# A change to a kernel

A Trainium2 kernel in Tile. Each change is traced through the code before it is run; then its result is given, and at the end why.

## The inputs

From the reference program:

~~~python
D_MODEL = 1024
BATCH = 1
SEQ = 512
DEPTH = 1
ML_HEADS = 4
ML_HEAD_DIM = 128
ML_WIDTH = ML_HEADS * ML_HEAD_DIM
ML_CHUNK = 128
CONV_WIDTH = 4
ATT_Q_HEADS = 8
ATT_KV_HEADS = 2
ATT_HEAD_DIM = 64
ATT_WIDTH = ATT_Q_HEADS * ATT_HEAD_DIM
ATT_KV_WIDTH = ATT_KV_HEADS * ATT_HEAD_DIM
WINDOW = 128
ROPE_THETA = 10000.0
D_MIX = ML_WIDTH + ATT_WIDTH
COL_SIZES = (2 * ML_WIDTH, ML_WIDTH, ML_WIDTH, ML_HEADS, ML_HEADS, ATT_WIDTH, ATT_KV_WIDTH, ATT_KV_WIDTH)
SPLIT_POINTS = tuple(sum(COL_SIZES[:i + 1]) for i in range(len(COL_SIZES) - 1))
D_IN_PROJ = sum(COL_SIZES)
N_GROUPS = 4
EXPERTS_PER_GROUP = 8
N_EXPERTS = N_GROUPS * EXPERTS_PER_GROUP
TOP_K_INNER = 2
D_EXPERT = 256
LN_EPS = 1e-5
ALPHA = (2.0 * DEPTH) ** 0.25
BETA = (8.0 * DEPTH) ** -0.25
kernel_name = "hymba_mlstm_swa_hiermoe_deepnorm"
~~~

The reference program's inputs, by name, type and shape:

~~~text
x: float32 [1, 512, 1024]
w_in: float32 [1, 1024, 2824]
conv_w: float32 [1, 4, 1024]
conv_b: float32 [1, 1024]
mlstm_gate_bias: float32 [1, 2, 4]
mlstm_norm_w: float32 [1, 512]
attn_sinks: float32 [1, 8]
w_out: float32 [1, 1024, 1024]
ln1_w: float32 [1, 1024]
ln1_b: float32 [1, 1024]
w_group_router: float32 [1, 1024, 4]
b_group_router: float32 [1, 4]
w_expert_router: float32 [1, 1024, 32]
b_expert_router: float32 [1, 32]
w_exp_gate: float32 [1, 32, 1024, 256]
w_exp_up: float32 [1, 32, 1024, 256]
w_exp_down: float32 [1, 32, 256, 1024]
ln2_w: float32 [1, 1024]
ln2_b: float32 [1, 1024]
~~~

## The kernel

This version passes the check below. Parts that the changes do not touch are left out, as marked.

~~~python
from itertools import chain
import numpy as np
import concourse.bass as bass
import concourse.tile as tile
from concourse import mybir
from concourse._compat import with_exitstack
from concourse.masks import make_identity
F32 = mybir.dt.float32
F32R = mybir.dt.float32r
BF16 = mybir.dt.bfloat16
F16 = mybir.dt.float16
I32 = mybir.dt.int32
U32 = mybir.dt.uint32
AF = mybir.ActivationFunctionType
OP = mybir.AluOpType
AX = mybir.AxisListType
ENG = mybir.EngineType
T = 512
DM = 1024
NCH = 4
P = 128
DIN = 2824
NE = 32
DE = 256
CAP = 64
NBLK = 48
ALPHA = 2.0 ** 0.25
EPS = 1e-5
BIG = 200000.0
SLOT = 1056
N0, NM, NF, NR = 10, 15, 4, 10
FRONT = {"xc", "rows", "kT", "zt", "conv", "og", "st", "x1"}
XPAIRS = 1
NV = 2
def ap_of(src, offset, dims):
    return bass.AP(tensor=src.tensor, offset=src.offset + offset, ap=dims)
@with_exitstack
def layer_kernel(ctx, tc, x, w_in, conv_w, conv_b, gate_bias, norm_w, sinks, w_out, ln1_w, ln1_b,
# ... lines 39 to 41 left out
    V, A, G, TE, SP = nc.vector, nc.scalar, nc.gpsimd, nc.tensor, nc.sync
    C = ctx.enter_context(tc.tile_pool(name="consts", bufs=1))
    W = ctx.enter_context(tc.tile_pool(name="small", bufs=2))
    PS = ctx.enter_context(tc.tile_pool(name="psum", bufs=1, space=bass.MemoryType.PSUM))
    DR = ctx.enter_context(tc.tile_pool(name="dram", bufs=1, space=bass.MemoryType.DRAM))
    ctx.enter_context(tc.manual_schedule(engines={ENG.SP}))
    pools = {}
    def open_pool(key, n, size, side):
        cm = tc.tile_pool(name=key, bufs=n, side=side, reuse_waits="tile")
        pools[key] = (cm, cm.__enter__(), size)
    def close_pool(key):
        pools.pop(key)[0].__exit__(None, None, None)
    def slot(name, dt=F32, pool=None):
        _, p_, n = pools[pool or ("front" if name in FRONT else "mix")]
        return p_.tile([P, n], dt, tag="s", name=name)
    free = []
    def open_ring(key, n, side):
        open_pool(key, n, DM, side)
        free.extend([key] * n)
    def rslot(name, dt=F32):
        key = free.pop(0)
        return slot(name, dt, key)[:, :DM], key
# ... lines 64 to 68 left out
    def bank(name, n=512, tag="m"):
        return PS.tile([P, n], F32, tag=tag, name=name, bufs={"m": 4, "t": 2, "pj": 2}[tag])
    def show(name, ap):
        if dbg is not None and name in dbg:
            SP.dma_start(dbg[name], ap)
# ... lines 74 to 76 left out
    yd = DR.tile([2 * T, DM], F32, name="yd")
    COLS = [(2048, 264), (2312, 256), (2568, 256)] + [(256 * i, 256) for i in range(8)]
    raws = {}
    def load_w(i):
        c0, n = COLS[i]
        r = []
        for h in range(2):
            t = slot("wraw", pool="wr")[:, :4 * n].rearrange("p (j n) -> p j n", j=4)
            SP.dma_start(t, ap_of(win, h * 512 * DIN + c0, [[DIN, P], [P * DIN, 4], [1, n]]))
            r.append(t)
        raws[i] = r
# ... lines 88 to 94 left out
    ident = C.tile([P, P], F32, name="ident")
    make_identity(nc, ident)
    def bload(t, src, n):
        G.dma_start(t, ap_of(src, 0, [[0, P], [1, n]]))
        return t
    gbias = bload(C.tile([P, 8], F32, name="gbias"), gate_bias, 8)
    def par(*steps):
        steps = list(steps)
        while steps:
            for g in list(steps):
                if next(g, True):
                    steps.remove(g)
    def split(hi, lo, src, eng=V):
        A.activation(hi, src, AF.Copy)
        eng.tensor_tensor(lo, src, hi, op=OP.subtract)
    def mm3(o, lh, ll, rh, rl, start, stop):
        TE.matmul(o, lh, rh, start=start, stop=False)
        TE.matmul(o, ll, rh, start=False, stop=False)
        TE.matmul(o, lh, rl, start=False, stop=stop)
    def rsqrt(o, v, n):
        G.tensor_scalar(o, v, EPS, None, op0=OP.add)
        G.tensor_tensor(o, o, mhalf[:, 0:n], op=OP.pow)
    def ln_apply(xin, st, w, b, xo):
        mv = W.tile([P, 2], F32, name="lnmv")
        V.bn_aggr(mv, st)
        rs = W.tile([P, 1], F32, name="lnrs")
        rsqrt(rs, mv[:, 1:2], 1)
        for h in range(2):
            hs = slice(h * 512, (h + 1) * 512)
            V.scalar_tensor_tensor(xin[:, hs], xin[:, hs], mv[:, 0:1], w[:, hs], op0=OP.subtract,
                                   op1=OP.mult)
            V.scalar_tensor_tensor(xo[:, hs], xin[:, hs], rs, b[:, hs], op0=OP.mult, op1=OP.add)
    xh = [slot("xh", F32R, "xt").rearrange("p (j n) -> p j n", j=2) for _ in range(4)]
    xl = [slot("xl", F32R, "xt").rearrange("p (j n) -> p j n", j=2) for _ in range(4)]
    def x_t(c):
        for g in range(2):
            p_ = bank("xt", tag="t").rearrange("p (j n) -> p j n", j=4)
            for j in range(4):
                k = g * 4 + j
                TE.transpose(p_[:, j], xc[c][:, k * P:(k + 1) * P], ident)
            for h in range(2):
                q = g * 2 + h
                split(xh[q][:, :, c * P:(c + 1) * P], xl[q][:, :, c * P:(c + 1) * P],
                      p_[:, 2 * h:2 * h + 2])
    ws = {}
    def split_w(i):
        raw = raws.pop(i)
        n = COLS[i][1]
        r = []
        for h in range(2):
            hi = slot("wh", F32R, "wr")[:, :4 * n].rearrange("p (j n) -> p j n", j=4)
            lo = slot("wl", F32R, "wr")[:, :4 * n].rearrange("p (j n) -> p j n", j=4)
            split(hi, lo, raw[h])
            r.append((hi, lo))
        ws[i] = r
    def xs_mm(o, i, c):
        for j in range(8):
            hi, lo = ws[i][j // 4]
            cs = slice(c * P, (c + 1) * P)
            mm3(o, xh[j // 2][:, j % 2, cs], xl[j // 2][:, j % 2, cs], hi[:, j % 4], lo[:, j % 4],
                j == 0, j == 7)
# ... lines 156 to 159 left out
    gates = C.tile([P, NCH, 8], F32, name="gates")
    def unit_att(i, c):
        n = COLS[i][1]
        off = [0, 264, 520][i]
        p_ = bank("pj", tag="pj")
        xs_mm(p_[:, :n], i, c)
        if i == 0:
# ... lines 167 to 169 left out
        elif i == 1:
            A.copy(tq[c][:, off:off + n], p_[:, :n])
        else:
            A.copy(tq[c][:, off:648], p_[:, :648 - off])
            A.copy(av[:, c], p_[:, 648 - off:n])
    qk = []
    def qk_of(m):
        return qk[m // 2][:, m % 2]
    def unit_qk(m):
        i, half = 3 + m // 2, m % 2
        if not half:
            qk.append(slot("qk")[:, :DM].rearrange("p (j n) -> p j n", j=2))
        p_ = bank("pj", tag="pj")
        for j in range(8):
            hi, lo = ws[i][j // 4]
# ... lines 185 to 188 left out
        acc, th = cv[:, 0:T], cv[:, T:2 * T]
        A.activation(acc, p_, AF.Identity, bias=cb[:, m:m + 1], scale=cw[:, 3, m:m + 1])
        for j in range(3):
            s = 3 - j
            V.scalar_tensor_tensor(acc[:, s:], p_[:, :T - s], cw[:, j, m:m + 1], acc[:, s:],
                                   op0=OP.mult, op1=OP.add)
        A.activation(th, acc, AF.Tanh, scale=0.5)
        V.scalar_tensor_tensor(qk_of(m), th, 1.0, acc, op0=OP.add, op1=OP.mult)
    va, og = [], []
    def unit_v(i, h):
        hf = i - 7
        if not hf:
            va.append(slot("va")[:, :2 * 516].rearrange("p (c h d) -> p c h d", c=2, h=4))
            V.memset(va[h][:, :, :, 128:129], 1.0)
        p_ = bank("pj", tag="pj").rearrange("p (c n) -> p c n", c=2)
        for a in range(2):
            xs_mm(p_[:, a], i, 2 * h + a)
        A.copy(va[h][:, :, 2 * hf:2 * hf + 2, 0:128], p_.rearrange("p c (h d) -> p c h d", h=2))
    def unit_o(i, h):
        hf = i - 9
        if not hf:
            og.append(slot("og")[:, :DM].rearrange("p (c n) -> p c n", c=2))
        hs = slice(hf * 256, (hf + 1) * 256)
        p_ = bank("pj", tag="pj").rearrange("p (c n) -> p c n", c=2)
        for a in range(2):
            xs_mm(p_[:, a], i, 2 * h + a)
        A.activation(og[h][:, :, hs], p_, AF.Tanh, scale=0.5)
        V.scalar_tensor_tensor(og[h][:, :, hs], og[h][:, :, hs], 1.0,
                               nw[:, None, hs].to_broadcast([P, 2, 256]), op0=OP.add, op1=OP.mult)
    kT = slot("kT")[:, :DM].rearrange("p (v n) -> p v n", v=2)
    attT = []
# ... lines 220 to 242 left out
    def att_t(c):
        s = rq[c]
        if c % 2 == 0:
            attT.append(slot("attT")[:, :DM].rearrange("p (c g n) -> p c g n", c=2, g=4))
        p_ = bank("qt", tag="t").rearrange("p (j n) -> p j n", j=4)
        for j in range(4):
            TE.transpose(p_[:, j], s[:, j * P:(j + 1) * P], ident)
        A.copy(attT[c // 2][:, c % 2], p_)
        p2 = bank("kt", tag="t").rearrange("p (j n) -> p j n", j=4)
        for v in range(2):
            TE.transpose(p2[:, v], s[:, 512 + v * P:512 + (v + 1) * P], ident)
        A.copy(kT[:, :, c * P:(c + 1) * P], p2[:, 0:2])
    def att_s(c, v):
        if v == 0:
            pr[c] = slot("pr")[:, :DM].rearrange("p (h n) -> p h n", h=8)
            den[c] = W.tile([P, 5, 8], F32, name="den")
# ... lines 259 to 261 left out
        for a in range(2):
            for b in range(2):
                h = 4 * v + 2 * a + b
                rows = slice(64 * b, 64 * b + 64)
                o = pe[b][:, a] if c else pe[b][:, a, 1]
                TE.matmul(o, attT[c // 2][rows, c % 2, h // 2], kT[rows, v, k0:(c + 1) * P], start=True, stop=True)
        smv = sm.rearrange("p (a b) n -> p b a n", b=2)
        for b in range(2):
            if c:
                A.copy(smv[:, b], pe[b][:, :, 0])
            else:
                G.memset(smv[:, b], -1e30)
        for b in range(2):
            V.copy_predicated(smv[:, b], ktri[:, None].to_broadcast([P, 2, P]), pe[b][:, :, 1])
        d = den[c]
        hs = slice(4 * v, 4 * v + 4)
# ... lines 278 to 281 left out
        for h in range(4 * v, 4 * v + 4):
            A.activation(pr[c][:, h], pr[c][:, h], AF.Exp, bias=d[:, 2, h:h + 1], scale=0.125,
                         accum_out=d[:, 4, h:h + 1])
        A.activation(d[:, 3, hs], d[:, 3, hs], AF.Exp)
        V.tensor_add(d[:, 4, hs], d[:, 4, hs], d[:, 3, hs])
        V.reciprocal(d[:, 4, hs], d[:, 4, hs])
        for h in range(4 * v, 4 * v + 4):
            A.activation(pr[c][:, h], pr[c][:, h], AF.Copy, scale=d[:, 4, h:h + 1])
    pT = {}
    def att_p(c, v):
        p_ = bank("pt", tag="t").rearrange("p (h n) -> p h n", h=4)
        for h in range(4):
            TE.transpose(p_[:, h], pr[c][:, 4 * v + h], ident)
        t = slot("pT")[:, :DM].rearrange("p (t h n) -> p t h n", t=2, h=4)
        pT[c, v] = t
        V.tensor_mul(t[:, 1], p_, triu[:, None].to_broadcast([P, 4, P]))
        if c:
            V.tensor_mul(t[:, 0], p_, kprev[:, None].to_broadcast([P, 4, P]))
    def att_o(c):
        p_ = bank("av")
        for t in ((0, 1) if c else (1,)):
            for v in range(2):
                TE.matmul(p_[64 * v:64 * v + 64], av[:, c - 1 + t, 64 * v:64 * v + 64],
                          pT[c, v][:, t].rearrange("p h n -> p (h n)"),
                          start=(t == 0 or c == 0), stop=(t == 1))
        A.copy(attT[c // 2][:, c % 2], p_.rearrange("p (g n) -> p g n", g=4))
# ... lines 308 to 313 left out
    mcol = C.tile([P, 4], F32, name="mcol")
    tok = C.tile([P, 4, NCH, 4], F32, name="tok")
    dec = C.tile([P, NCH, 4], F32, name="dec")
    V.memset(mcol, 0.0)
    def gates_lf():
        f = gates[:, :, 4:8]
        u = W.tile([P, NCH, 4], F32, name="glf")
        V.scalar_tensor_tensor(u, f, -1.0, f, op0=OP.mult, op1=OP.min)
        A.activation(u, u, AF.Exp)
        A.activation(u, u, AF.Ln, bias=1.0)
        V.scalar_tensor_tensor(lfp[:, :, 0:4], f, 0.0, u, op0=OP.min, op1=OP.subtract)
        V.tensor_copy(ip[:, :, 0:4], gates[:, :, 0:4])
    def gates_rows():
        l2 = lfp.rearrange("p c h -> p (c h)")
        p_ = bank("gr", tag="t")
        TE.matmul(p_[:, 0:P], l2, triu, start=True, stop=True)
        TE.matmul(p_[:, P:2 * P], ip.rearrange("p c h -> p (c h)"), ident, start=True, stop=False)
        TE.matmul(p_[:, P:2 * P], l2, ntriu, start=False, stop=True)
        ab, ta = row[0], row[1]
        V.tensor_copy(ab, p_[:, 0:P])
# ... lines 334 to 336 left out
        for c in range(NCH - 1):
            r = slice(32 * c, 32 * c + 4)
            V.scalar_tensor_tensor(mcol[32 * c + 32:32 * c + 36, 0:1], cm[r, P - 1:P], mcol[r, 0:1],
                                   ab[r, P - 1:P], op0=OP.max, op1=OP.add)
        V.tensor_scalar(cm, cm, mcol[:, 0:1], None, op0=OP.max)
        V.tensor_scalar(mcol[:, 1:2], cm[:, P - 1:P], -1.0, None, op0=OP.mult)
        V.tensor_tensor(ab, ab, cm, op=OP.add)
        A.activation(row[3], cm, AF.Exp, bias=mcol[:, 0:1], scale=-1.0)
        A.activation(row[4], ab, AF.Exp, scale=-1.0)
        A.activation(row[5], ta, AF.Exp, bias=mcol[:, 1:2])
        A.activation(mcol[:, 2:3], mcol[:, 0:1], AF.Exp, bias=mcol[:, 1:2])
        V.tensor_scalar(cm, cm, -1.0, None, op0=OP.mult)
    def gates_tok():
        p_ = bank("gt", tag="t").rearrange("p (q n) -> p q n", q=4)
        for q, r in enumerate((1, 3, 4, 5)):
            TE.transpose(p_[:, q], row[r], ident)
        V.tensor_copy(tok, p_.rearrange("p q (c h) -> p q c h", c=NCH)[:, :, :, 0:4])
        V.tensor_scalar(tok[:, 3], tok[:, 3], 0.25 * 128.0 ** -0.5, None, op0=OP.mult)
        p2 = bank("gd", tag="t")
        TE.matmul(p2[:, 0:P], mcol[:, 2:3].to_broadcast([P, P]), ident, start=True, stop=True)
        V.tensor_copy(dec, p2[:, 0:P].rearrange("p (c h) -> p c h", c=NCH)[:, :, 0:4])
    st = {}
    hml = {}
    def ml_w(c):
        p_ = bank("mw").rearrange("p (h n) -> p h n", h=4)
        TE.matmul(p_, identb, negm[:, None].to_broadcast([P, 4, P]), start=True, stop=False)
        for h in range(4):
            r = 32 * c + h
            TE.matmul(p_[:, h], ident[:, r:r + 1].to_broadcast([P, P]), row[2], start=False, stop=h == 3)
        st[c] = slot("st")[:, :DM].rearrange("p (t h n) -> p t h n", t=2, h=4)
        for h in range(4):
            A.activation(st[c][:, 0, h], p_[:, h], AF.Exp, bias=tok[:, 0, c, h:h + 1])
    def ml_s(c):
        p_ = bank("ms").rearrange("p (h n) -> p h n", h=4)
        cs = slice(c * P, (c + 1) * P)
        for h in range(4):
            TE.matmul(p_[:, h], qk_of(4 + h)[:, cs], qk_of(h)[:, cs], start=True, stop=True)
        V.scalar_tensor_tensor(st[c][:, 0], p_, 0.25 * 128.0 ** -0.5, st[c][:, 0], op0=OP.mult,
                               op1=OP.mult)
        if c < NCH - 1:
            p2 = bank("mk", tag="t").rearrange("p (h n) -> p h n", h=4)
            for h in range(4):
                TE.transpose(p2[:, h], qk_of(4 + h)[:, cs], ident)
            for h in range(4):
                A.activation(st[c][:, 1, h], p2[:, h], AF.Copy, scale=tok[:, 3, c, h:h + 1])
    def ml_n(c):
        cs = slice(c * P, (c + 1) * P)
# ... lines 384 to 388 left out
        sm = W.tile([P, 4, 4], F32, name="mls")
        for g in range(2):
            pi = bank("ni")[:, 0:258].rearrange("p (h d) -> p h d", h=2)
            for a in range(2):
                h = 2 * g + a
                TE.matmul(pi[:, a], st[c][:, 0, h], vc[:, h], start=True, stop=True)
            if c:
                pc = bank("nc")[:, 0:258].rearrange("p (h d) -> p h d", h=2)
                for a in range(2):
                    h = 2 * g + a
                    TE.matmul(pc[:, a], qk_of(h)[:, cs], cst[:, h], start=True, stop=True)
                for a in range(2):
                    h = 2 * g + a
                    A.activation(num[:, h], pc[:, a], AF.Copy, scale=tok[:, 1, c, h:h + 1])
                V.tensor_add(num[:, 2 * g:2 * g + 2], num[:, 2 * g:2 * g + 2], pi)
            else:
                A.copy(num[:, 2 * g:2 * g + 2], pi)
        V.scalar_tensor_tensor(sm[:, 0], num[:, :, 128], -1.0, num[:, :, 128], op0=OP.mult, op1=OP.max)
# ... lines 407 to 409 left out
        bs = W.tile([P, 4, 6], F32, name="mlb")
        mv = W.tile([P, 4, 2], F32, name="mlmv")
# ... lines 412 to 418 left out
    def ml_g(c):
        hc = hml[c // 2][:, c % 2].rearrange("p h d -> p (h d)")
        V.tensor_mul(hc, hc, og[c // 2][:, c % 2])
    def ml_c(c):
        vc = va[c // 2][:, c % 2]
        for g in range(2):
            pu = bank("nu")[:, 0:258].rearrange("p (h d) -> p h d", h=2)
            for a in range(2):
                h = 2 * g + a
                TE.matmul(pu[:, a], st[c][:, 1, h], vc[:, h], start=True, stop=True)
            for a in range(2):
                h = 2 * g + a
                if c:
                    V.scalar_tensor_tensor(cst[:, h], cst[:, h], dec[:, c, h:h + 1], pu[:, a],
                                           op0=OP.mult, op1=OP.add)
                else:
                    V.tensor_copy(cst[:, h], pu[:, a])
    def part(e, i):
        src = (w_gate, w_up, w_down)[i // 2][0]
        a = src[e] if isinstance(e, int) else src[bass.ds(e, 1)].rearrange("o k n -> (o k) n")
        a = a.rearrange("(p j) n -> p j n", p=P)
        return a[:, i - 4] if i >= 4 else a[:, 4 * (i % 2):4 * (i % 2) + 4]
    def load_part(e, i):
        t, key = rslot("we")
        keys.append(key)
        if i < 4:
            t = t.rearrange("p (j n) -> p j n", j=4)
        SP.dma_start(t, part(e, i))
        return t
    keys = []
    def release(p, down):
        free.extend(keys[12 * p + 8:12 * p + 12] if down else keys[12 * p:12 * p + 8])
    loads = [(p, i, b) for p in range(16) for i in range(6) for b in range(2)]
    pairs = {p: ([], []) for p in range(16)}
    def prefetch(n):
        while loads and n > 0:
            p, i, b = loads.pop(0)
            pairs[p][b].append(load_part(2 * p + b, i))
            n -= 1
    def load_pair(es):
        r = ([], [])
        for i in range(6):
            for b in range(2):
                r[b].append(load_part(es[b], i))
        return r
    def need(i):
        if i not in raws:
            load_w(i)
        split_w(i)
    with tc.manual_schedule(engines={ENG.PE, ENG.DVE, ENG.Activation}):
        x_t(0)
        need(0)
# ... lines 471 to 475 left out
    identb = C.tile([P, P], BF16, name="identb")
    G.tensor_copy(identb, ident)
    onesb = C.tile([P, P], BF16, name="onesb")
    G.memset(onesb, 1.0)
    def tri(name, mult, op, dt=F32, val=1.0, fill=0.0):
        t = C.tile([P, P], F32, name=name) if dt == F32 else W.tile([P, P], F32, name="trif", bufs=1)
        G.memset(t, val)
        G.affine_select(t, t, pattern=[[mult, P]], compare_op=op, fill=fill, base=0,
                        channel_multiplier=-mult)
        if dt == F32:
            return t
        u = C.tile([P, P], dt, name=name)
        G.tensor_copy(u, t)
        return u
    sink = bload(C.tile([P, 8], F32, name="sink"), sinks, 8)
# ... lines 491 to 495 left out
    cw = C.tile([P, 4, 8], F32, name="cw")
    for j in range(4):
        G.dma_start(cw[:, j], ap_of(conv_w, j * DM, [[1, P], [P, 8]]))
    cb = C.tile([P, 8], F32, name="cb")
# ... lines 500 to 504 left out
    ntriu = C.tile([P, P], F32, name="ntriu")
    G.tensor_scalar(ntriu, triu, -1.0, None, op0=OP.mult)
    kprev = C.tile([P, P], F32, name="kprev")
    G.tensor_scalar(kprev, triu, -1.0, 1.0, op0=OP.mult, op1=OP.add)
    nw = bload(csn[:, 512:1024], norm_w, 512)
    G.tensor_scalar(nw, nw, 0.5, None, op0=OP.mult)
    rw = C.tile([P, 8, 36], F32, name="rw")
    G.dma_start(rw[:, :, 0:4], ap_of(w_gr, 0, [[4, P], [4 * P, 8], [1, 4]]))
    G.dma_start(rw[:, :, 4:36], ap_of(w_er, 0, [[32, P], [32 * P, 8], [1, 32]]))
    rb = C.tile([P, 36], F32, name="rb")
    G.dma_start(rb[:, 0:4], ap_of(b_gr, 0, [[0, P], [1, 4]]))
    G.dma_start(rb[:, 4:36], ap_of(b_er, 0, [[0, P], [1, 32]]))
    mhalf = C.tile([P, 4], F32, name="mhalf")
    G.memset(mhalf, -0.5)
    iot = C.tile([P, 2 * P], F32, name="iot")
    G.iota(iot, pattern=[[1, 2 * P]], base=0, channel_multiplier=0, allow_small_or_imprecise_dtypes=True)
    iot64 = C.tile([P, 7], F32, name="iot64")
    G.iota(iot64, pattern=[[64, 7]], base=64, channel_multiplier=0, allow_small_or_imprecise_dtypes=True)
    destc = C.tile([P, NCH, 2], F32, name="destc")
    G.iota(destc, pattern=[[P, NCH], [T, 2]], base=1, channel_multiplier=1,
           allow_small_or_imprecise_dtypes=True)
    zt = slot("zt")[:, :DM]
    G.memset(zt, 0.0)
# ... lines 528 to 554 left out
    for u, (i, f, a) in enumerate(units):
        if 3 <= u < 11:
            SP.dma_start(yd[(u - 3) * P:(u - 2) * P], zt)
        if i not in ws:
            need(i)
        f(*a)
        for t in fill.pop(u, []):
            t[0](*t[1:])
    assert not fill
    prefetch(N0)
    wo = w_out[0]
    wos = {}
    def load_wo(kt):
        t = slot("wo", pool="wr")[:, :DM]
        if kt < 4:
            SP.dma_start(t, wo[kt * P:(kt + 1) * P])
        else:
            for v in range(2):
                SP.dma_start(t[64 * v:64 * v + 64], ap_of(wo, (512 + v * 256 + (kt - 4) * 64) * DM,
                                                          [[DM, 64], [1, DM]]))
        pool = "wr" if kt >= 4 else "xt"
        hi = slot("woh", F32R, pool)[:, :DM]
        lo = slot("wol", F32R, pool)[:, :DM]
        split(hi, lo, t, V if kt >= 4 else G)
        wos[kt] = (hi, lo)
    x1, x1h, x1l, amh, mlm, pys = [], [], [], {}, {}, {}
    def pair_of(d, c, name):
        if c // 2 not in d:
            d[c // 2] = [slot(name, F32R)[:, :DM].rearrange("p (c k n) -> p c k n", c=2, k=4)
                         for _ in range(2)]
        return [t[:, c % 2] for t in d[c // 2]]
    def att_split(c):
        hi, lo = pair_of(amh, c, "ams")
        split(hi, lo, attT[c // 2][:, c % 2])
    def ml_split(c):
        p_ = bank("mt", tag="t").rearrange("p (h n) -> p h n", h=4)
        for h in range(4):
            TE.transpose(p_[:, h], hml[c // 2][:, c % 2, h], ident)
        hi, lo = pair_of(mlm, c, "mls")
        split(hi, lo, p_)
    def out_mm(c, att, halves=(0, 1)):
        hi, lo = pair_of(amh if att else mlm, c, "")
        if att:
            pys[c] = [bank("py", tag="pj" if c == 2 else "m") for _ in range(2)]
        for h in halves:
            hs = slice(h * 512, (h + 1) * 512)
            for k in range(4):
                wh, wl = wos[4 * att + k]
                mm3(pys[c][h], hi[:, k], lo[:, k], wh[:, hs], wl[:, hs], bool(att) and k == 0,
                    not att and k == 3)
    def vec(name, src, t=None):
        t = slot(name)[:, :DM] if t is None else t
        SP.dma_start(t, ap_of(src, 0, [[0, P], [1, DM]]))
        return t
    ohs = C.tile([P, NCH, NE], BF16, name="ohs")
    rsc = slot("rsc")
    oh = rsc[:, 768:1024].rearrange("p (c k e) -> p c k e", c=NCH, k=2)
    rank = C.tile([P, NCH, 2], F32, name="rank")
    idf = C.tile([P, NCH, 2], F32, name="idf")
    cola = C.tile([P, NCH, 2], F32, name="cola")
    cwt = C.tile([P, NCH, 2], F32, name="cwt")
    gl8s = [C.tile([P, 8], F32, name=f"gl8{i}") for i in range(NCH)]
# ... lines 617 to 619 left out
    def norm_a(c, halves=(0, 1)):
        xc_ = x1[c]
        if c not in n1:
            n1[c] = (W.tile([P, 2, 6], F32, name="lnst"), W.tile([P, 4], F32, name="lnmv"))
        s6, mv = n1[c]
        for h in halves:
            hs = slice(h * 512, (h + 1) * 512)
            V.scalar_tensor_tensor(xc_[:, hs], xc_[:, hs], ALPHA, pys[c][h], op0=OP.mult, op1=OP.add)
            V.bn_stats(s6[:, h], xc_[:, hs])
        if 1 in halves:
            V.bn_aggr(mv[:, 0:2], s6)
            rsqrt(mv[:, 2:3], mv[:, 1:2], 1)
    def norm_b(c):
# ... lines 633 to 636 left out
        for h in range(2):
            hs = slice(h * 512, (h + 1) * 512)
            if c < NV:
                A.activation(xc_[:, hs], xc_[:, hs], AF.Identity, bias=mv[:, 3:4], scale=mv[:, 2:3])
                G.tensor_mul(xc_[:, hs], xc_[:, hs], l1w[:, hs])
                G.tensor_add(xc_[:, hs], xc_[:, hs], l1b[:, hs])
            else:
                V.scalar_tensor_tensor(xc_[:, hs], xc_[:, hs], mv[:, 0:1], l1w[:, hs], op0=OP.subtract,
                                       op1=OP.mult)
                yield
                V.scalar_tensor_tensor(xc_[:, hs], xc_[:, hs], mv[:, 2:3], l1b[:, hs], op0=OP.mult,
                                       op1=OP.add)
                yield
        show(f"x1{c}", xc_)
    def x1_split(c):
        v = x1[c].rearrange("p (q j) -> p j q", j=8)
        x1h.append(slot("x1h", F32R)[:, :DM].rearrange("p (j q) -> p j q", j=8))
        x1l.append(slot("x1l", F32R)[:, :DM].rearrange("p (j q) -> p j q", j=8))
        split(x1h[c], x1l[c], v, G)
    xts = {}
    def route_t(c):
        xt = slot("x1T")[:, :DM].rearrange("p (j n) -> p j n", j=8)
        xts[c] = xt
        for g in range(2):
            p_ = bank("rt", tag="t").rearrange("p (j n) -> p j n", j=4)
            for j in range(4):
                k = 4 * g + j
                TE.transpose(p_[:, j], x1[c][:, k * P:(k + 1) * P], ident)
            A.copy(xt[:, 4 * g:4 * g + 4], p_)
    pls = {}
    def route_m(c):
        pls[c] = bank("lg")
        for j in range(8):
            TE.matmul(pls[c][:, 0:36], xts[c][:, j], rw[:, j], start=j == 0, stop=j == 7)
    rds = {}
    def route_d(c):
        lg = W.tile([P, 36], F32, name="lg", bufs=4)
# ... lines 674 to 678 left out
        gm = W.tile([P, 8], F32, name="gm", bufs=4)
        gi = W.tile([P, 8], U32, name="gi")
# ... lines 681 to 684 left out
        r = W.tile([P, 12], F32, name="rr", bufs=4)
        V.tensor_copy(r[:, 3:4], gi[:, 0:1])
        yield
        og_ = W.tile([P, 4], F32, name="ohg")
# ... lines 689 to 693 left out
        ev = W.tile([P, 8], F32, name="ev", bufs=4)
        ix = W.tile([P, 8], U32, name="ix")
# ... lines 696 to 707 left out
    def route_w(c):
# ... lines 709 to 711 left out
        ex = W.tile([P, 4], F32, name="rex")
# ... lines 713 to 717 left out
        yield
        V.tensor_scalar(r[:, 9:10], r[:, 8:9], 1.0, None, op0=OP.add)
        yield
        V.reciprocal(r[:, 9:10], r[:, 9:10])
# ... lines 722 to 728 left out
    def route_r(c):
        pk = bank("rk")
        TE.matmul(pk[:, 0:NE], stril, ohs[:, c], start=True, stop=c == 0)
        for b in range(c):
            TE.matmul(pk[:, 0:NE], onesb, ohs[:, b], start=False, stop=b == c - 1)
        t2 = W.tile([P, 2, NE], F32, name="rkt")
        V.tensor_mul(t2, oh[:, c], pk[:, None, 0:NE].to_broadcast([P, 2, NE]))
        yield
        V.tensor_reduce(rank[:, c], t2, axis=AX.X, op=OP.add)
        yield
        V.scalar_tensor_tensor(cola[:, c], idf[:, c], float(CAP), rank[:, c], op0=OP.mult, op1=OP.add)
        yield
        u = W.tile([P, 2], F32, name="over")
# ... lines 742 to 745 left out
    def hot_tiles():
        return slot("ohr", F32R)[:, :DM].rearrange("p (c s) -> p c s", c=NCH)
    def hot(o, c, col):
        V.tensor_scalar(o[:, c], iot, col[:, 0:1], None, op0=OP.is_equal)
        yield
        V.scalar_tensor_tensor(o[:, c], iot, col[:, 1:2], o[:, c].bitcast(F32), op0=OP.is_equal, op1=OP.add)
        yield
    def pick(p_, j2, o, c, g, n=2):
        for s, w in enumerate((x1h, x1l)):
            TE.matmul(p_[:, j2, 0:P * n], w[c][:, 2 * g + j2], o[:, c, 0:P * n], start=c == 0 and s == 0 and j2 == 0,
                      stop=c == NCH - 1 and s == 1 and j2 == 1)
    def pick_out(xs, p_, g, n=2):
        d = xs[g // 2][:, 2 * (g % 2):2 * (g % 2) + 2, 0:P * n]
        if g % 2:
            V.tensor_copy(d, p_[:, :, 0:P * n])
        else:
            A.copy(d, p_[:, :, 0:P * n])
    def xs_tiles():
        return [slot("xs")[:, :DM].rearrange("p (j n) -> p j n", j=4) for _ in range(2)]
    def hots(p):
        o, steps = hots_of(p)
        par(steps)
        return o
    def hots_of(p):
        ts = hot_tiles()
        def steps():
            t = W.tile([P, 8], F32, name="pcol")
            V.tensor_scalar(t, cola.rearrange("p c k -> p (c k)") if p < 16 else q[:, 6], -float(P * p),
                            None, op0=OP.add)
            yield
            for c in range(NCH):
                yield from hot(ts, c, t[:, 2 * c:2 * c + 2])
        return ts, steps()
    def pairs_x(o, n):
        xs = xs_tiles()
        for g in range(4):
            p_ = bank("xp", tag="t").rearrange("p (j n) -> p j n", j=2)
            for j in range(2):
                for c in range(NCH):
                    pick(p_, j, o, c, g, n)
            pick_out(xs, p_, g, n)
        return xs
    oh0 = None
    def first_hot(c):
        nonlocal oh0
        if c == 0:
            oh0 = hot_tiles()
        return hot(oh0, c, cola[:, c])
    xp0 = []
    def first_pick(c):
        if c == 0:
            xp0.extend(bank("xp", tag=t).rearrange("p (j n) -> p j n", j=2) for t in ("pj", "pj", "m", "m"))
        for g in range(4):
            for j in range(2):
                pick(xp0[g], j, oh0, c, g)
    NP = 16 + XPAIRS
    def pair_gu(xs, b, wa, wb):
        pg = bank("pg")
        for u in range(2):
            for j in range(8):
                for ab, w in enumerate((wa, wb)):
                    TE.matmul(pg[64 * ab:64 * ab + 64, 256 * u:256 * u + 256],
                              xs[j // 4][:, j % 4, P * b + 64 * ab:P * b + 64 * ab + 64], w[2 * u + j // 4][:, j % 4],
                              start=j == 0, stop=j == 7)
        return pg
    def pair_h(pg):
        h = W.tile([P, DE], F32, name="hid")
        A.activation(h, pg[:, 0:256], AF.Silu)
        V.tensor_mul(h, h, pg[:, 256:512])
        return h
    def dn_t(h):
        ph = bank("ph", tag="t")[:, 0:256].rearrange("p (j n) -> p j n", j=2)
        hv = h.rearrange("p (q j) -> p j q", j=2)
        for j in range(2):
            TE.transpose(ph[:, j], hv[:, j], ident)
        ht = W.tile([P, DE], F32, name="ht").rearrange("p (j n) -> p j n", j=2)
        V.tensor_copy(ht, ph)
        return ht
    def dn_mm(ht, wt):
        py = [bank("yo"), bank("yo")]
        for j in range(2):
            for ab in range(2):
                w = wt(ab, 4 + j)
                for u in range(2):
                    TE.matmul(py[u][64 * ab:64 * ab + 64], ht[:, j, 64 * ab:64 * ab + 64],
                              w[:, 512 * u:512 * u + 512], start=j == 0, stop=j == 1)
        return py
    def put(ys, si):
        G.indirect_dma_start(out=yd[:, :], out_offset=bass.IndirectOffsetOnAxis(ap=si, axis=0),
                             in_=ys, in_offset=None, bounds_check=2 * T - 1, oob_is_err=False)
    def scaled(py, cs, ys=None):
        ys = slot("ys")[:, :DM] if ys is None else ys
        A.activation(ys[:, 0:512], py[0], AF.Copy, scale=cs)
        V.tensor_scalar(ys[:, 512:1024], py[1], cs, None, op0=OP.mult)
        return ys
    def finish(py, si, cs, ys=None):
        put(scaled(py, cs, ys), si)
    def held(*w):
        return lambda ab, i: w[ab][i]
    q = C.tile([P, 7, 8], F32, name="slq")
    rk8 = rank.rearrange("p c k -> p (c k)")
    id8 = idf.rearrange("p c k -> p (c k)")
    idxs = C.tile([P, NBLK // 2], I32, name="idxs")
    eid = C.tile([1, 16], I32, name="eid")
    more = C.tile([1, 2], I32, name="more")
    xcn = C.tile([NE, 10], F32, name="xcn")
    xi = C.tile([P, NE], F32, name="xi")
    xb = C.tile([P, NE], F32, name="xb")
    tv = C.tile([P, 2, NBLK // 2], F32, name="tv")
    cws = C.tile([P, NBLK // 2], F32, name="cws")
    tabs = []
    def slots_a():
        pn = bank("cnt")
        for c in range(NCH):
            TE.matmul(pn[0:NE, 0:1], ohs[:, c], onesb[:, 0:1], start=c == 0, stop=c == NCH - 1)
        V.tensor_copy(xcn[:, 8:9], pn[0:NE, 0:1])
        yield
        V.tensor_scalar(xcn[:, 0:7], iot64[0:NE], xcn[:, 8:9], None, op0=OP.is_lt)
        yield
        V.tensor_reduce(xcn[:, 9:10], xcn[:, 0:7], axis=AX.X, op=OP.add)
        yield
    def slots_b():
# ... lines 868 to 872 left out
        xcb = xcn[:, 9:10].to_broadcast([NE, P])
        TE.matmul(px[:, 0:NE], xcb, triu[0:NE, 0:NE], start=True, stop=True)
        V.tensor_copy(xi, px[:, 0:NE])
        yield
        TE.matmul(px[:, 64:64 + NE], xcb, ident[0:NE, 0:NE], start=True, stop=True)
        V.tensor_sub(xb, xi, px[:, 64:64 + NE])
        yield
# ... lines 880 to 882 left out
        yield
        V.tensor_reduce(q[:, 0], tmp, axis=AX.X, op=OP.add)
        yield
        V.tensor_tensor(tmp[:, :, 0:7], rk8[:, :, None].to_broadcast([P, 8, 7]),
                        iot64[:, None].to_broadcast([P, 8, 7]), op=OP.is_ge)
        yield
        V.tensor_reduce(q[:, 1], tmp[:, :, 0:7], axis=AX.X, op=OP.add)
        yield
        V.scalar_tensor_tensor(q[:, 2], q[:, 1], -64.0, rk8, op0=OP.mult, op1=OP.add)
        yield
        V.scalar_tensor_tensor(q[:, 3], q[:, 1], 31.0, q[:, 0], op0=OP.add, op1=OP.add)
        yield
        V.tensor_sub(q[:, 3], q[:, 3], id8)
# ... lines 896 to 901 left out
        yield
        V.scalar_tensor_tensor(q[:, 6], q[:, 3], float(CAP), q[:, 2], op0=OP.mult, op1=OP.add)
        yield
        V.tensor_tensor(ohr, iot[:, None, 0:CAP].to_broadcast([P, 8, CAP]),
# ... lines 906 to 913 left out
    def slots_c():
# ... lines 915 to 923 left out
        V.tensor_scalar(tv[:, 1], tv[:, 0], 0.0, BIG, op0=OP.is_equal, op1=OP.mult)
        V.scalar_tensor_tensor(tv[:, 1], tv[:, 0], -1.0, tv[:, 1], op0=OP.add, op1=OP.add)
        V.tensor_copy(idxs, tv[:, 1])
        ecm = rsc[0:1, 256:768].rearrange("p (a e) -> p a e", a=16)
        V.tensor_tensor(ecm, xi[0:1, None].to_broadcast([1, 16, NE]),
                        iot[0:1, 0:16, None].to_broadcast([1, 16, NE]), op=OP.is_le)
        ef = C.tile([1, 20], F32, name="ef")
        V.tensor_reduce(ef[:, 0:16], ecm, axis=AX.X, op=OP.add)
        V.tensor_scalar(eid, ef[:, 0:16], float(NE - 1), None, op0=OP.min)
        V.tensor_scalar(ef[:, 16:17], xi[0:1, NE - 1:NE], 0.5, 0.25, op0=OP.mult, op1=OP.add)
        V.tensor_copy(more[:, 0:1], ef[:, 16:17])
        V.tensor_scalar(more[:, 1:2], xi[0:1, NE - 1:NE], 2.0 * XPAIRS + 0.5, None, op0=OP.is_gt)
# ... lines 936 to 942 left out
    for c in range(NCH):
        x1.append(slot("x1")[:, :DM])
        G.tensor_copy(x1[c][:, 0:1], attT[1][:, 1, 0, 0:1])
        SP.dma_start(x1[c], x2[c * P:(c + 1) * P])
    l1w, l1b = vec("l1w", ln1_w), vec("l1b", ln1_b)
    for h in range(2):
        show(f"att{h}", attT[h].rearrange("p c g n -> p (c g n)"))
# ... lines 950 to 965 left out
    prefetch(NR)
    xs = xs_tiles()
    with tc.manual_schedule(engines={ENG.PE, ENG.DVE, ENG.Pool}):
        route_t(0)
        out_mm(2, 0)
# ... lines 971 to 998 left out
        for g in range(4):
            pick_out(xs, xp0[g], g)
        par(slots_a())
        pg = pair_gu(xs, 0, *pairs[0])
        hn, steps = hots_of(2)
        par(slots_b(), *[route_w(c) for c in range(NCH)], steps)
        hs01 = [pair_h(pg)]
        hs01.append(pair_h(pair_gu(xs, 1, *pairs[1])))
        slots_c()
    close_pool("front")
    close_pool("xt")
    open_ring("ring2", 8 + NF, "right")
    prefetch(8 + NF)
    for n, t in (("idxs", idxs), ("eid", eid), ("cwt", cwt), ("idf", idf), ("rank", rank)):
        show(n, t)
    tokc = C.tile([P, 4], F32, name="tokc")
    for k in range(2):
        t, d = tokc[:, 2 * k:2 * k + 1], tv[:, 0, 15 + k:16 + k]
        V.tensor_scalar(t, d, T + 0.5, -float(T), op0=OP.is_gt, op1=OP.mult)
        V.scalar_tensor_tensor(t, d, -1.0, t, op0=OP.add, op1=OP.add)
        V.tensor_scalar(tokc[:, 2 * k + 1:2 * k + 2], t, -2.0 * P, None, op0=OP.add)
    ys01 = [scaled(dn_mm(dn_t(hs01[p]), held(*pairs[p])), cws[:, p:p + 1]) for p in range(2)]
    xs = pairs_x(hn, 2)
    for d in range(2):
        for p in range(2):
            release(p, d > 0)
    prefetch(24)
    hn = hots(4)
    for p in range(2):
        put(ys01[p], idxs[:, p:p + 1])
    prev = None
    for p in range(2, 16):
        release(p, False)
        if p > 2:
            release(p - 1, True)
        if p + 2 < 16:
            while loads and free:
                prefetch(1)
        elif p == 14:
            pairs[16] = load_pair([SP.value_load(eid[0:1, k:k + 1], min_val=0, max_val=NE - 1)
                                   for k in range(2)])
        wa, wb = pairs.pop(p)
        h = pair_h(pair_gu(xs, p % 2, wa, wb))
        if prev:
            ht = dn_t(prev[0])
        if p % 2:
            xs = pairs_x(hn, min(2, NP - p - 1))
            if p + 3 < NP:
                hn = hots(p + 3)
        if prev:
            finish(dn_mm(ht, held(*prev[1:])), idxs[:, p - 1:p], cws[:, p - 1:p])
        prev = (h, wa, wb)
    release(15, False)
    release(15, True)
    def base(c):
        z = rslot("xa")[0]
        G.tensor_add(z.rearrange("p (q j) -> p j q", j=8), x1h[c].bitcast(F32), x1l[c].bitcast(F32))
        return z
    def tail_loads():
        ya = []
        for c in range(NCH):
            ya.append([rslot("ya")[0] for _ in range(2)])
            for k in range(2):
                SP.dma_start(ya[c][k], yd[k * T + c * P:k * T + (c + 1) * P])
        return ya
    def halves(f):
        for h in range(2):
            f(h, slice(h * 512, (h + 1) * 512))
    def add_y(z, y):
        halves(lambda h, hs: V.scalar_tensor_tensor(z[:, hs], z[:, hs], ALPHA, y[0][:, hs], op0=OP.mult, op1=OP.add))
        halves(lambda h, hs: V.tensor_add(z[:, hs], z[:, hs], y[1][:, hs]))
    zb = {}
    def comb_z(c, z):
        zb[c] = [bank("zc", tag=("pj", "m", "m", "t")[c]) for _ in range(2)]
        halves(lambda h, hs: TE.matmul(zb[c][h], ident, z[:, hs], start=True, stop=False))
    def comb_y(c, k):
        oh2, yh, yl = held_y[k]
        for t in (yh, yl):
            halves(lambda h, hs: TE.matmul(zb[c][h], oh2[:, c * P:(c + 1) * P], t[:, hs], start=False,
                                           stop=k == 1 and t is yl))
    def norm_out(c, z):
        p_ = zb[c]
        s6 = W.tile([P, 2, 6], F32, name="lnst")
        halves(lambda h, hs: V.bn_stats(s6[:, h], p_[h]))
        mv = W.tile([P, 4], F32, name="lnmv")
        V.bn_aggr(mv[:, 0:2], s6)
        rsqrt(mv[:, 2:3], mv[:, 1:2], 1)
        V.tensor_scalar(mv[:, 3:4], mv[:, 2:3], mv[:, 0:1], -1.0, op0=OP.mult, op1=OP.mult)
        for h in range(2):
            hs = slice(h * 512, (h + 1) * 512)
            A.activation(z[:, hs], p_[h], AF.Identity, bias=mv[:, 3:4], scale=mv[:, 2:3])
            V.tensor_mul(z[:, hs], z[:, hs], l2[0][:, hs])
            G.tensor_add(z[:, hs], z[:, hs], l2[1][:, hs])
        SP.dma_start(o2[c * P:(c + 1) * P], z)
    def keep(k, py):
        oh2 = rslot("oh2", F32R)[0][:, 0:T]
        for i in range(2):
            V.tensor_scalar(oh2[:, 256 * i:256 * i + 256], iot, tokc[:, 2 * k + i:2 * k + i + 1], None,
                            op0=OP.is_equal)
        yh, yl = rslot("yh", F32R)[0], rslot("yl", F32R)[0]
        cs = cws[:, 15 + k:16 + k]
        def part_(u, us):
            A.activation(yh[:, us], py[u], AF.Copy, scale=cs)
            V.scalar_tensor_tensor(yl[:, us], py[u], cs, yh[:, us], op0=OP.mult, op1=OP.subtract)
        halves(part_)
        held_y.append((oh2, yh, yl))
    held_y = []
    l2 = [vec("l2", w, rslot("l2")[0]) for w in (ln2_w, ln2_b)]
    xa = [base(c) for c in range(NCH)]
    ya = tail_loads()
    keep(0, dn_mm(dn_t(prev[0]), held(*prev[1:])))
    wa, wb = pairs.pop(16)
    pg = pair_gu(xs, 0, wa, wb)
    for c in range(2):
        add_y(xa[c], ya[c])
    comb_z(0, xa[0])
    comb_y(0, 0)
    keep(1, dn_mm(dn_t(pair_h(pg)), held(wa, wb)))
    comb_y(0, 1)
    for c in range(NCH):
        if c:
            if c > 1:
                add_y(xa[c], ya[c])
            comb_z(c, xa[c])
            comb_y(c, 0)
            comb_y(c, 1)
        norm_out(c, xa[c])
    dcol = C.tile([P, 8], F32, name="dcol")
    def dyn_pair(it):
        ig = W.tile([P, 1], I32, name="dig")
        V.tensor_copy(ig, idxs[:, bass.ds(it + 16, 1)])
        cs = W.tile([P, 1], F32, name="dcs")
        V.tensor_copy(cs, cws[:, bass.ds(it + 16, 1)])
        V.tensor_scalar(dcol, dcol, -float(P), None, op0=OP.add)
        es = [SP.value_load(eid[0:1, bass.ds(it * 2 + i, 1)], min_val=0, max_val=NE - 1)
              for i in range(2)]
        o = hot_tiles()
        for c in range(NCH):
            par(hot(o, c, dcol[:, 2 * c:2 * c + 2]))
        xd = pairs_x(o, 1)
        wd = [rslot("wd")[0] for _ in range(2)]
        def dload(ab, i):
            w = wd[ab]
            SP.dma_start(w.rearrange("p (j n) -> p j n", j=4) if i < 4 else w, part(es[ab], i))
            return w
        pg = bank("pg")
        for u in range(2):
            for g in range(2):
                for ab in range(2):
                    w = dload(ab, 2 * u + g).rearrange("p (j n) -> p j n", j=4)
                    for j in range(4):
                        TE.matmul(pg[64 * ab:64 * ab + 64, 256 * u:256 * u + 256],
                                  xd[g][:, j, 64 * ab:64 * ab + 64], w[:, j], start=g + j == 0,
                                  stop=g + j == 4)
        finish(dn_mm(dn_t(pair_h(pg)), dload), ig, cs, xd[0].rearrange("p j n -> p (j n)"))
    free.extend(["ring0"] * N0 + ["ring1"] * NR + ["ring2"] * (8 + NF))
    nmore = nc.values_load(more[0:1, 1:2], min_val=0, max_val=1)
    with tc.For_i(0, nmore, 1):
        V.tensor_scalar(dcol, q[:, 6], -float(P * (NP - 1)), None, op0=OP.add)
        nx = nc.values_load(more[0:1, 0:1], min_val=0, max_val=8)
        with tc.For_i(XPAIRS, nx, 1) as it:
            dyn_pair(it)
        xa = [base(c) for c in range(NCH)]
        ya = tail_loads()
        for c in range(NCH):
            add_y(xa[c], ya[c])
            comb_z(c, xa[c])
            comb_y(c, 0)
            comb_y(c, 1)
            norm_out(c, xa[c])
    close_pool("ring2")
    close_pool("ring1")
    close_pool("mix")
    close_pool("ring0")
_INS = ["x", "w_in", "conv_w", "conv_b", "mlstm_gate_bias", "mlstm_norm_w", "attn_sinks", "w_out",
        "ln1_w", "ln1_b", "w_group_router", "b_group_router", "w_expert_router", "b_expert_router",
        "w_exp_gate", "w_exp_up", "w_exp_down", "ln2_w", "ln2_b"]
def rope_tables():
    half = 32
    inv = (np.float32(10000.0) ** (-np.arange(half, dtype=np.float32) / np.float32(half))).astype(np.float32)
    ang = np.arange(T, dtype=np.float32)[:, None] * inv[None, :]
    c, s = np.cos(ang).astype(np.float32), np.sin(ang).astype(np.float32)
    return (np.ascontiguousarray(np.concatenate([c, c], 1)),
            np.ascontiguousarray(np.concatenate([-s, s], 1)))
def kernel(**inputs):
    import concourse.bacc as bacc
    from concourse.bass_utils import run_bass_kernel_spmd
    nc = bacc.Bacc("TRN2", target_bir_lowering=False, num_devices=1)
    arrays, args = {}, []
    named = [(n, np.ascontiguousarray(inputs[n])) for n in _INS]
    named += list(zip(("rope_cos", "rope_sin"), rope_tables()))
    for name, a in named:
        arrays[f"in_{name}"] = a
        args.append(nc.dram_tensor(f"in_{name}", a.shape, mybir.dt.from_np(a.dtype),
                                   kind="ExternalInput").ap())
    args.append(nc.dram_tensor("out_0", (1, T, DM), F32, kind="ExternalOutput").ap())
    with tile.TileContext(nc) as tc:
        layer_kernel(tc, *args)
    r = run_bass_kernel_spmd(nc, [arrays], core_ids=[0])
    return r.results[0]["out_0"]
~~~

## The check

Each version is built for the chip and then run in the instruction-level simulator with its race detector on. The run must end, and the outputs must be finite and agree with the reference within bounds. A version can fail by a data race, a semaphore race, a deadlock, NaN or inf, wrong values, a read of memory that it has not written, or a refusal by the build. The simulator fills memory that was never written with NaN and refuses most reads of bytes that still belong to an earlier tile. Tile gives a tile its slot at its first write; tiles of one tag take their slots in the order in which the code first writes them, while other ready work may be reordered; a deadlock over slots is found when the kernel is built. The race detector takes semaphore waits and drains, with what follows from them, as order. Queue order serves between TensorE's matmuls and transposes, except in the row-tile case below; on another engine it does not order a compute instruction's write after an earlier compute instruction's read, whatever the distance. It also counts as data races, when nothing orders them, two engines on one PSUM bank and 32-partition quadrant, reads included; two matmuls from different row tiles of one tiling mode into one bank and quadrant; and two Pool instructions in which different Q7 cores both read or both write the same 16 partitions, the cores being counted from each operand's start partition. A wait on an engine's compute instruction covers its earlier compute instructions. Most reads of SBUF or PSUM bytes last written under another tensor's name are refused, padding included.

## Change 1, to the kernel above

~~~diff
--- before.py
+++ after.py
@@ -1049,10 +1049,10 @@
             finish(dn_mm(ht, held(*prev[1:])), idxs[:, p - 1:p], cws[:, p - 1:p])
         prev = (h, wa, wb)
     release(15, False)
-    release(15, True)
     def base(c):
         z = rslot("xa")[0]
         G.tensor_add(z.rearrange("p (q j) -> p j q", j=8), x1h[c].bitcast(F32), x1l[c].bitcast(F32))
+        A.activation(z, z, AF.Copy, scale=ALPHA)
         return z
     def tail_loads():
         ya = []
@@ -1064,13 +1064,16 @@
     def halves(f):
         for h in range(2):
             f(h, slice(h * 512, (h + 1) * 512))
-    def add_y(z, y):
-        halves(lambda h, hs: V.scalar_tensor_tensor(z[:, hs], z[:, hs], ALPHA, y[0][:, hs], op0=OP.mult, op1=OP.add))
-        halves(lambda h, hs: V.tensor_add(z[:, hs], z[:, hs], y[1][:, hs]))
+    def add_y(eng, z, y):
+        halves(lambda h, hs: eng.tensor_add(z[:, hs], z[:, hs], y[:, hs]))
     zb = {}
     def comb_z(c, z):
-        zb[c] = [bank("zc", tag=("pj", "m", "m", "t")[c]) for _ in range(2)]
-        halves(lambda h, hs: TE.matmul(zb[c][h], ident, z[:, hs], start=True, stop=False))
+        if c not in zb:
+            zb[c] = [bank("zc", tag=("pj", "m", "m", "t")[c]) for _ in range(2)]
+            first = True
+        else:
+            first = False
+        halves(lambda h, hs: TE.matmul(zb[c][h], ident, z[:, hs], start=first, stop=False))
     def comb_y(c, k):
         oh2, yh, yl = held_y[k]
         for t in (yh, yl):
@@ -1090,39 +1093,56 @@
             V.tensor_mul(z[:, hs], z[:, hs], l2[0][:, hs])
             G.tensor_add(z[:, hs], z[:, hs], l2[1][:, hs])
         SP.dma_start(o2[c * P:(c + 1) * P], z)
+    def keep_slots():
+        held_y.append((rslot("oh2", F32R)[0][:, 0:T], rslot("yh", F32R)[0], rslot("yl", F32R)[0]))
     def keep(k, py):
-        oh2 = rslot("oh2", F32R)[0][:, 0:T]
+        oh2, yh, yl = held_y[k]
         for i in range(2):
             V.tensor_scalar(oh2[:, 256 * i:256 * i + 256], iot, tokc[:, 2 * k + i:2 * k + i + 1], None,
                             op0=OP.is_equal)
-        yh, yl = rslot("yh", F32R)[0], rslot("yl", F32R)[0]
         cs = cws[:, 15 + k:16 + k]
         def part_(u, us):
             A.activation(yh[:, us], py[u], AF.Copy, scale=cs)
             V.scalar_tensor_tensor(yl[:, us], py[u], cs, yh[:, us], op0=OP.mult, op1=OP.subtract)
         halves(part_)
-        held_y.append((oh2, yh, yl))
     held_y = []
+    keep_slots()
     l2 = [vec("l2", w, rslot("l2")[0]) for w in (ln2_w, ln2_b)]
     xa = [base(c) for c in range(NCH)]
     ya = tail_loads()
     keep(0, dn_mm(dn_t(prev[0]), held(*prev[1:])))
+    release(15, True)
+    keep_slots()
     wa, wb = pairs.pop(16)
-    pg = pair_gu(xs, 0, wa, wb)
-    for c in range(2):
-        add_y(xa[c], ya[c])
-    comb_z(0, xa[0])
-    comb_y(0, 0)
-    keep(1, dn_mm(dn_t(pair_h(pg)), held(wa, wb)))
-    comb_y(0, 1)
-    for c in range(NCH):
-        if c:
-            if c > 1:
-                add_y(xa[c], ya[c])
-            comb_z(c, xa[c])
-            comb_y(c, 0)
-            comb_y(c, 1)
-        norm_out(c, xa[c])
+    with tc.manual_schedule(engines={ENG.PE, ENG.DVE, ENG.Pool}):
+        h = pair_h(pair_gu(xs, 0, wa, wb))
+        ht = dn_t(h)
+        comb_z(0, xa[0])
+        comb_y(0, 0)
+        comb_z(3, xa[3])
+        comb_y(3, 0)
+        keep(1, dn_mm(ht, held(wa, wb)))
+        add_y(G, xa[1], ya[1][0])
+        comb_z(0, ya[0][0])
+        comb_z(0, ya[0][1])
+        comb_y(0, 1)
+        add_y(V, xa[1], ya[1][1])
+        comb_z(1, xa[1])
+        comb_y(1, 0)
+        comb_y(1, 1)
+        norm_out(0, xa[0])
+        add_y(V, xa[2], ya[2][0])
+        add_y(V, xa[2], ya[2][1])
+        comb_z(2, xa[2])
+        comb_y(2, 0)
+        comb_y(2, 1)
+        norm_out(1, xa[1])
+        comb_z(3, ya[3][0])
+        comb_z(3, ya[3][1])
+        comb_y(3, 1)
+        norm_out(2, xa[2])
+        norm_out(3, xa[3])
+    zb.clear()
     dcol = C.tile([P, 8], F32, name="dcol")
     def dyn_pair(it):
         ig = W.tile([P, 1], I32, name="dig")
@@ -1161,8 +1181,8 @@
         xa = [base(c) for c in range(NCH)]
         ya = tail_loads()
         for c in range(NCH):
-            add_y(xa[c], ya[c])
-            comb_z(c, xa[c])
+            for t in (xa[c], *ya[c]):
+                comb_z(c, t)
             comb_y(c, 0)
             comb_y(c, 1)
             norm_out(c, xa[c])
~~~

### Trace

1. Hunks in order.
 - After the pair loop, `release(15, True)` goes away; `base` gains an in-place ScalarE scale by ALPHA on the xa ring tile.
 - `add_y` takes an engine and one y; `comb_z` may accumulate into an existing `zb[c]` (banks pj, m, m, t).
 - `keep_slots()` pops three ring keys (oh2, yh, yl); `keep` uses `held_y[k]`.
 - The tail calls `keep_slots()` before `l2`, `xa`, `ya`; it calls `release(15, True)` and a second `keep_slots()` after `keep(0, ...)`.
 - The static tail goes under `manual_schedule` for PE, DVE and Pool in a new order; `zb.clear()` follows.
 - The dynamic tail uses `comb_z` on xa and both ya.

2. `base`: Pool writes z whole, then ScalarE reads and writes z, both under the same tile, so Tile orders them. `A.activation(z, z, AF.Copy, scale=ALPHA)` has SBUF operands and an immediate scale, which is legal. The value becomes ALPHA·x1, and y0 and y1 are added with weight one, matching the old formula.

3. Does `comb_z` accumulate rightly? First call: `start=first` is True over a full 512-column bank, so every column is opened. Later calls use start=False, and the Trainium skill's PSUM page says such a matmul adds where the written bit is set, which it is. The final `comb_y(c, 1)` stops the group. For c=0 the sum is xa0, k=0 terms, ya00, ya01, k=1 terms; c=1 has xa1 with ya10 on Pool and ya11 on DVE; c=2 both on DVE; c=3 has both on PE. Each y occurs once. In `For_i`, `zb` was cleared, so the first t opens the bank. Values agree.

4. PSUM tags. comb_z(0) takes both pj; comb_z(3) both t, after `ht` has been evacuated from its t bank; `dn_mm` takes two of four m, then c=1 takes two and c=2 two more after keep(1) reads py. `pg` is m too, read before. No cycle over banks appears.

5. Ring slots: which ring does each tail tile draw? `rslot` pops keys FIFO, while a slot is taken at first write. Sizes: ring0 10, ring1 10, ring2 12 (the `free.extend` near the end confirms). The ring0 and ring1 opening lines are left out; their opening order is taken from `prefetch(N0)` and then `prefetch(NR)`. Keys 0–9 are r0, 10–19 r1, 20–31 r2. The four releases before `prefetch(24)` give keys 32–55 = r0×8, r1×8, r0×2, r1×2, r2×4.

6. The loop, by hand (keys loaded at each p).
 - p=2: 56–63 r2. p=3: 64–67 r0, 68–71 r1, 72–75 r0. p=4: 76–77 r0, 78–79 r1, 80–83 r2, 84–87 r1.
 - p=5: 88–91 r2, 92–95 r0, 96–99 r2. p=6: 100–105 r0, 106–111 r1. p=7: 112–115 r1, 116–123 r2. p=8: 124–127 r2, 128–135 r0.
 - p=9: 136–143 r1, 144–145 r0, 146–147 r1. p=10: 148–159 r2. p=11: 160–163 r0, 164–167 r1, 168–171 r0.
 - p=12: 172–173 r0, 174–175 r1, 176–179 r2, 180–183 r1. p=13: 12 free, 8 loads left: 184–187 r2, 188–191 r0; r2×4 remain.
 - p=14: free is r2×4, r0×6, r1×6; pair 16 takes twelve: 192–195 r2, 196–201 r0, 202–203 r1. Left: r1×4.
 - p=15: adds 180–187 (r1×4, r2×4) and 176–179 (r2×4).
 
 So free = r1×8, r2×8. After the loop `release(15, False)` runs a second time: r1×4, r2×4 more, by name only. In ring1 the two remaining real holders are keys 202 and 203, part i=5 of pair 16, a down weight read only by `dn_mm` of pair 16.

7. Before the change: l2×2, xa×4, ya00, ya01 fill the eight r1 places; six ya, oh2_0 and yh_0 fill r2; yl_0 and the three tiles of keep 1 are r1 beyond capacity. There yl_0 and oh2_1 inherit ya00 and ya01 once `add_y(xa[0], ya[0])` has read them, and yh_1, yl_1 inherit keys 202–203 after pair 16's `dn_mm`. The count resolves without a cycle, agreeing with the passing version.

8. After the change the pops are: keep 0's oh2, yh, yl → r1×3; l2 → r1×2; xa0–xa2 → r1×3; xa3 → r2; ya00–ya30 → r2×7; ya31, the 17th, → duplicate r1; then keep 1 → r1×3. The moved `release(15, True)` appends r0×4 behind the remaining duplicates, so it alters none of these pops.

9. Ring1 in first-write order: l2 (2), xa0, xa1, xa2, ya31, then in `keep(0)` oh2_0, yh_0, yl_0. With keys 202 and 203 live, ten slots hold 2 + 2 + 3 + 1 + oh2_0 + yh_0 = 10. `V.scalar_tensor_tensor(yl[:, us], ...)` for yl_0 needs an eleventh, hence a release.

10. Who can release first? Each holder is tested.
 - Keys 202–203: after `keep(1, dn_mm(ht, held(wa, wb)))`.
 - l2: last read in `norm_out(3, xa[3])`.
 - xa0–xa2: after their `norm_out` stores; `norm_out(0)` needs `comb_y(0, 1)`.
 - ya31: after `comb_z(3, ya[3][1])`, near the end.
 - oh2_0, yh_0: after the last `comb_y(c, 0)`.
 
 The PE order is now fixed: pair_gu, dn_t, comb_z(0), `comb_y(0, 0)`, comb_z(3), comb_y(3, 0), and only then `dn_mm`. `comb_y(0, 0)` multiplies yl from `held_y[0]`, so it needs yl_0. Thus yl_0 waits for a slot, each candidate release is behind `comb_y(0, 0)`, and that waits for yl_0. The cycle closes.

11. Could some freedom break it? Swapping first writes within the tag is not allowed, and PE cannot move `dn_mm` forward under the manual schedule. The other rings cannot lend a slot, since the pool is fixed by the key. The old escape, an early read of ya00 and ya01 in ring1, vanished because those tiles now sit in ring2.

12. Weighing: arithmetic, banks and operands close. The ring1 shortage is independent of timing, and slot cycles are found while building. The forecast is a deadlock over yl_0's slot in ring1, reported when the kernel is built; the residual doubt is in the unseen lines that open the first two rings.

Verdict before the run: it deadlocks (chance of passing: 7 in 100).

### Result

The version deadlocked.

~~~text
DeadlockException: Deadlock detected!
Tile yl_4903 (needed by I-4954, InstTensorScalarPtr from kernel.py::1106) is waiting for a slot of tag 's' of pool 'ring1' (bufs=10); all of that tag's slots are held by l2_4904, l2_4906, oh2_4901, we_4709, we_4711, xa_4908, xa_4911, xa_4914, ya_4933, yh_4902.
If the tiles on a line above must be live at the same time, raise bufs= for their tag or give some of them another tag.
  line 1215, in kernel: with tile.TileContext(nc) as tc:
~~~

## Trying a fix

Steps 8 to 10 found this: ring1's ten holders in the message are we_4709 and we_4711 (keys 202, 203), two l2, three xa, ya_4933 (ya31), oh2_4901 and yh_4902; yl_4903 is the eleventh. The repair must name a place that pair 16's gate or up weights free before `comb_y(0, 0)`; the second `release(15, False)` names none.

~~~diff
--- before.py
+++ after.py
@@ -1049,5 +1049,5 @@
             finish(dn_mm(ht, held(*prev[1:])), idxs[:, p - 1:p], cws[:, p - 1:p])
         prev = (h, wa, wb)
-    release(15, False)
+    release(16, False)
     def base(c):
         z = rslot("xa")[0]
@@ -1172,5 +1172,5 @@
                                   stop=g + j == 4)
         finish(dn_mm(dn_t(pair_h(pg)), dload), ig, cs, xd[0].rearrange("p j n -> p (j n)"))
-    free.extend(["ring0"] * N0 + ["ring1"] * NR + ["ring2"] * (8 + NF))
+    free[:] = ["ring0"] * N0 + ["ring1"] * NR + ["ring2"] * (8 + NF)
     nmore = nc.values_load(more[0:1, 1:2], min_val=0, max_val=1)
     with tc.For_i(0, nmore, 1):
~~~

Keys 192 to 199 give r2×4 and r0×4. Ring1 then holds eight tail tiles and keys 202 and 203: ten. Ring2 holds xa3, eight ya and keep 1's three: twelve, the last four after `pair_gu` of pair 16. Without the list reset, eight leftover ring0 names would send all fourteen dynamic pops to ring0; with it ring0 gets ten and ring1 four beside five held. A fault in the reordered tail may still hide. Chance of passing: 83 in 100.

The patched version passed the check.

The run confirms that the shortage in ring1 is gone and no second fault stopped the check; the patched version was not run on a chip. The patch cures the fault and keeps the change, but by the count of keys `ya[3][1]` and keep 1's tiles now rely on the ring2 places that pair 16's gate weights free. The cause's "must name a place" is too strong: `l2` tiles outside ring1 would also free room. The list reset was not tested alone.

## Why change 1 failed

A key in `free` stands for a slot only if a tile really gives one up. That follows from `rslot` and `release` in the code. The shortage becomes a deadlock because `comb_y(0, 0)` reads yl_0, and the last use of every ring1 holder comes after `comb_y(0, 0)` in the order that the code fixes. Before change 1 the false ring1 keys did no harm, since `ya[0]` lay in ring1 and `add_y(xa[0], ya[0])` could free its two tiles.

On a chip. The build stops while the instructions are being ordered, so no program exists and nothing reaches a chip.

The trace in hindsight. The forecast was right. Steps 8 to 10 decided it: the pop order, the ring1 sum, and the test that every holder is released behind `comb_y(0, 0)`.

One detail of step 10 is false: the last read of `l2` is not in `norm_out(3, xa[3])`, since the `norm_out(c, xa[c])` of the closing `For_i` reads `l2` again. That release comes still later, so the conclusion stands.

Step 5 rested on left-out lines for the opening of ring0 and ring1; "bufs=10" settles ring1's size, and the closing `free.extend` gives the others. Step 7's account of which tile inherits which slot in the old kernel is not shown by any message, though that kernel passed.

To carry over. When a change reorders pops from a list of pool keys, recount which pool each tile draws from and whether each key stands for a slot really freed. Then, for any tile beyond its tag's `bufs`, check that the last use of some holder does not itself wait, whether through data, a fixed engine order, the tag's order of first writes or otherwise, for the first write of that tile.
